# A change to a kernel

A Trainium2 kernel in raw Bass. Each change is traced through the code before it is run; then its result is given, and at the end why.

## The inputs

From the reference program:

~~~python
D_MODEL = 2048
BATCH = 1
SEQ = 512
DEPTH = 1
MEM_LEN = 256
A_HEADS = 6
A_HEAD_DIM = 128
A_KV_RANK = 256
IDX_HEADS = 16
IDX_DIM = 64
TOPK_MAX = 256
Q_BLOCK = 128
B_HEADS = 12
B_KV_HEADS = 2
B_HEAD_DIM = 64
WINDOW = 128
BAND_BLOCK = 128
C_HEADS = 4
C_HEAD_DIM = 128
NUM_BUCKETS = 32
MAX_DISTANCE = 128
EPS = 1e-6
A_WIDTH = A_HEADS * A_HEAD_DIM
B_WIDTH = B_HEADS * B_HEAD_DIM
B_KV_WIDTH = B_KV_HEADS * B_HEAD_DIM
C_WIDTH = C_HEADS * C_HEAD_DIM
N_BRANCH = 3
IN_SIZES = (A_WIDTH, A_KV_RANK, IDX_HEADS * IDX_DIM, IDX_DIM, IDX_HEADS, A_WIDTH,
            B_WIDTH, B_KV_WIDTH, B_KV_WIDTH, B_WIDTH,
            C_WIDTH, C_WIDTH,
            N_BRANCH * D_MODEL)
IN_COLS = sum(IN_SIZES)
HEAD_DIM = 64
MIX_WIDTH = D_MODEL
N_HEADS_A = (MIX_WIDTH // 2) // HEAD_DIM
N_HEADS_B = (MIX_WIDTH // 2) // HEAD_DIM
WIDTH_A = N_HEADS_A * HEAD_DIM
WIDTH_B = N_HEADS_B * HEAD_DIM
IN_WIDTH = 4 * WIDTH_A + 4 * WIDTH_B
T5_MAX_DISTANCE = 1024
GRID_W = 64
NA_ROWS = 8
def setup_inputs(seed=0):
    out = dict(first_inputs(seed))
    for name, value in second_inputs(seed + 1).items():
        if name != "x":
            out[name + "_2"] = value
    return out
def setup_inputs(seed=0):
    import zlib
    import numpy as np
    out = dict(_drawn_inputs(seed))
    spreads = {}
    factors = {'norm_g': 4.299,
     'kv_norm_g': 8.0,
     'idx_k_ln_g': 7.492,
     'idx_k_ln_b': 8.0,
     'q_norm_a': 8.0,
     'k_norm_a': 8.0,
     'q_norm_b': 8.0,
     'k_norm_b': 8.0,
     'sinks_b': 27.52,
     'mem_norm_g': 8.0,
     'q_norm_c': 8.0,
     'k_norm_c': 8.0,
     'gate_bias': 8.0,
     't5_bias_2': 7.757,
     'na_rpb_2': 6.154,
     'ln_bias_2': 2.842}
    for name, (base, spread) in spreads.items():
        noise = np.random.default_rng([zlib.crc32(name.encode()), seed]).standard_normal(out[name].shape)
        drawn = base * np.exp(spread * noise) if base else spread * noise
        out[name] = __import__('jax').numpy.asarray(drawn.astype(out[name].dtype))
    for name, factor in factors.items():
        out[name] = (out[name] * factor).astype(out[name].dtype)
    return out
~~~

## The kernel

This version passes the check below. Parts that the changes do not touch are left out, as marked.

~~~python
from contextlib import ExitStack
import numpy as np
import concourse.bass as bass
from concourse import mybir
F32 = mybir.dt.float32
F32R = mybir.dt.float32r
ACT = mybir.ActivationFunctionType
ALU = mybir.AluOpType
AX = mybir.AxisListType
P = 128
D, T, MEM = 2048, 512, 256
KT = D // P
TB = T // P
GC = 256
CK = 8
# ... lines 16 to 27 left out
G_IQ, G_Q, G_GATE, G_MIX = 8, 12, 20, 28
G_UP, G_WO, G_IN2, G_OUT2 = 52, 60, 68, 100
N_GROUPS = 108
G_S0, G_S1 = G_Q + 2, G_MIX
C_S0 = 2 * G_S0
# ... lines 33 to 73 left out
def constants():
# ... lines 75 to 85 left out
    for half in range(2):
        pick[[32 * half, 64 + 32 * half], half] = 1.0
# ... lines 88 to 97 left out
def build_kernel(nc, wst, xt_in, mem_in, par_in, con_in, pos_in, tab1_in, tab2_in, rpb_in, lng_in, lnb_in, out):
    out_v = out.rearrange("a (b p) d -> (a b) p d", p=P)
    x_d = nc.dram_tensor("x_d", [KT, P, T], F32).ap()
# ... lines 101 to 118 left out
    with ctx:
# ... lines 120 to 124 left out
        def sb_at(name, shape, at, dt=F32):
            return nc.alloc_sbuf_tensor_at(name, shape, dt, offset=at)
        def sem(name):
            return ctx.enter_context(nc.semaphore(name))
        KB = 1024
        W_AT, RA, RB, Y = region(48 * KB), region(64 * KB), region(64 * KB), region(0)
        w_raw = [sb_at(f"w_raw{i}", [P, CK * GC], W_AT + 8 * KB * i) for i in range(2)]
        w_hi = [sb_at(f"w_hi{i}", [P, CK * GC], W_AT + 8 * KB * (2 + i), F32R) for i in range(2)]
        w_lo = [sb_at(f"w_lo{i}", [P, CK * GC], W_AT + 8 * KB * (4 + i), F32R) for i in range(2)]
        act_a = [sb_at(f"act_a{i}", [P, KT, T], RA + 32 * KB * i, F32R) for i in range(2)]
        act_b = [sb_at(f"act_b{i}", [P, KT, T], RB + 32 * KB * i, F32R) for i in range(2)]
        o_raw = sb_at("o_raw", [P, KT, T], RB + 32 * KB)
        x_raw = sb_at("x_raw", [P, KT, T], RB + 32 * KB)
        mem_t = [sb_at(f"mem_t{i}", [P, KT, MEM], RB + 16 * KB * i, F32R) for i in range(2)]
        mem_raw = sb_at("mem_raw", [P, 8, 2 * MEM], Y)
        pos = sb_at("pos", [97, ROW_A + ROW_B + ROW_2], RB)
        rows_1a = sb_at("rows_1a", [HEADS_A, ROW_A], RB + 24 * KB)
        rows_1b = sb_at("rows_1b", [ITEMS_B, 2 * ROW_B], RB + 27 * KB)
# ... lines 143 to 146 left out
        raw_m = w_raw + [sb_at(f"raw_m{i}", [P, CK * GC], RA + 8 * KB * i) for i in range(2)]
        hi_m = w_hi + [sb_at(f"hi_m{i}", [P, CK * GC], RA + 16 * KB + 8 * KB * i, F32R) for i in range(2)]
        lo_m = w_lo + [sb_at(f"lo_m{i}", [P, CK * GC], RA + 48 * KB + 8 * KB * i, F32R) for i in range(2)]
        ik_hi_w = sb_at("ik_hi_w", [P, CK * GC], RB + 8 * KB, F32R)
        ik_lo_w = sb_at("ik_lo_w", [P, CK * GC], RB + 16 * KB, F32R)
        o = 32 * KB
        ckv_t = [sb_at(f"ckv_t{i}", [P, 2, T], RB + o + 4 * KB * i, F32R) for i in range(2)]
        ckv_n = sb_at("ckv_n", [P, TB, 256], RB + o + 8 * KB)
        ckv_f = sb_at("ckv_f", [P, 2, T], RB + o + 12 * KB)
        bkv_n = sb_at("bkv_n", [P, TB, 256], RB + o + 16 * KB)
        kb_n = sb_at("kb_n", [P, TB, 2, 2, 64], RB + o + 20 * KB)
        ik_n = sb_at("ik_n", [P, TB, 80], RB + o + 24 * KB)
        ik_f = sb_at("ik_f", [80, T], RB + o + 26 * KB)
        ik_d = sb_at("ik_d", [P, TB, 2, 64], RB + o + 26 * KB)
        kt_b = sb_at("kt_b", [P, 2, T], RB + o + 12 * KB)
        kt_a = sb_at("kt_a", [P, HEADS_A, T], RB + o)
        mem_kn = sb_at("mem_kn", [P, 2, C_W], Y + 8 * KB)
        mem_vn = sb_at("mem_vn", [P, 2, C_W], Y + 12 * KB)
        k_nat = sb_at("k_nat", [P, TB, A_W], RB)
        v_nat = sb_at("v_nat", [P, TB, A_W], RB + 12 * KB)
        kt_c = sb_at("kt_c", [P, HEADS_C, MEM], RB + o + 20 * KB)
        sq_w = sb_at("sq_w", [P, 1024], RB + o + 28 * KB)
        score = sb_at("score", [P, TB, T], RB)
        qb1 = [sb_at(f"qb1{i}", [P, T], RB + 8 * KB + 2 * KB * i) for i in range(2)]
        kb1 = [sb_at(f"kb1{i}", [P, T], RB + 12 * KB + 2 * KB * i) for i in range(2)]
        vb1 = [sb_at(f"vb1{i}", [P, TB, P], RB + 16 * KB + 2 * KB * i) for i in range(2)]
        gb1 = [sb_at(f"gb1{i}", [P, T], RB + 20 * KB + 2 * KB * i) for i in range(2)]
        iq_hi = [sb_at(f"iq_hi{i}", [P, T], RB + o + 2 * KB * i, F32R) for i in range(2)]
        iq_lo = [sb_at(f"iq_lo{i}", [P, T], RB + o + 2 * KB * (2 + i), F32R) for i in range(2)]
        ik_parts = [sb_at(f"ik_part{i}", [P, T], RB + o + 2 * KB * (4 + i), F32R) for i in range(2)]
        bb1 = [sb_at(f"bb1{i}", [P, 2 * ROW_B - P], RB + 24 * KB + 3 * KB * i) for i in range(2)]
        qkvg = [[sb_at(f"qkvg{i}{c}", [P, T], RA + 2 * KB * (4 * i + c), F32R if c < 2 else F32) for c in range(4)]
                for i in range(2)]
        qk_lo_a = [[sb_at(f"qk_lo_a{i}{c}", [P, T], Y + 2 * KB * (2 * i + c), F32R) for c in range(2)] for i in range(2)]
        qk_lo_n = [[sb_at(f"qk_lo_n{i}{c}", [P, T], RA + (16, 60)[i] * KB + 2 * KB * c, F32R) for c in range(2)] for i in range(2)]
        q_raw = [sb_at(f"q_raw{i}", [P, T], RA + (24, 22)[i] * KB) for i in range(2)]
        b2 = [sb_at(f"b2_{i}", [P, 896], RA + (16, 56)[i // 2] * KB + 3584 * (i % 2)) for i in range(4)]
        nl = [sb_at(f"nl{i}", [P, 8, 64], RA + 24 * KB + 2 * KB * i) for i in range(2)]
        nb = [sb_at(f"nb{i}", [P, 4, 8, 32], (RA + 28 * KB if i < 2 else Y) + 4 * KB * (i % 2)) for i in range(4)]
        v_tok_a = [sb_at(f"v_tok_a{i}", [P, 4, P], RA + 36 * KB + 2 * KB * i) for i in range(2)]
        v_tok_n = [sb_at(f"v_tok_n{i}", [P, 4, 2, P], RA + (40, 36)[i] * KB) for i in range(2)]
        flip = sb_at("flip", [P, 4, 256], Y + 16 * KB)
        flip_a = [flip, sb_at("flip_a1", [P, 4, 256], RA + 40 * KB)]
        flip_n = [flip, sb_at("flip_n1", [P, 4, 256], RA + 56 * KB)]
        prob2_t = [sb_at(f"prob2_t{i}", [P, 4, 256], RA + 48 * KB + 4 * KB * i) for i in range(2)]
        th_2 = sb_at("th_2", [P, 2, T], RA + 44 * KB)
        z = sb_at("z", [P, TB, D], RA)
        ln_g = sb_at("ln_g", [P, D], RA + 32 * KB)
        ln_b = sb_at("ln_b", [P, D], RA + 40 * KB)
        w_hi_x = [sb_at("w_hi_x0", [P, CK * GC], RA + 48 * KB, F32R), sb_at("w_hi_x1", [P, CK * GC], Y, F32R)]
        w_lo_x = [sb_at("w_lo_x0", [P, CK * GC], RA + 56 * KB, F32R), sb_at("w_lo_x1", [P, CK * GC], Y + 8 * KB, F32R)]
        last_hi_w = [w_hi[0], w_hi_x[0], w_hi_x[1], w_hi[1]]
        last_lo_w = [w_lo[0], w_lo_x[0], w_lo_x[1], w_lo[1]]
        stage = [sb_at(f"stage{i}", [P, 2, T], Y + 4 * KB * i) for i in range(2)]
        prob = sb_at("prob", [P, 4, T], Y + 8 * KB)
        prob1_t = sb_at("prob1_t", [P, 4, 256], Y + 16 * KB)
        prob1_tk = [sb_at(f"prob1_tk{i}", [P, 4, P], RB + (30, 62)[i] * KB) for i in range(2)]
        flip_1 = [sb_at(f"flip_1{i}", [P, 4, 256], RB + 52 * KB + 4 * KB * i) for i in range(2)]
        o_st = [sb_at(f"o_st{i}", [P, T], Y + 20 * KB + 2 * KB * i) for i in range(2)]
        rbc = sb_at("rbc", [P, T], Y + 16 * KB)
        rdiag = sb_at("rdiag", [P, TB, P], Y + 18 * KB)
        tr_h = [sb_at(f"tr_h{i}", [P, T], Y + 2 * KB * i) for i in range(4)]
        sq_q = sb_at("sq_q", [P, 2, T], Y + 8 * KB)
        ssq_rows = sb_at("ssq_rows", [P, 256], W_AT + 44 * KB)
# ... lines 211 to 220 stand in the diff
        m_acc = sb_at("m_acc", [P, 2, T], Y + 12 * KB)
        m_tmp = sb_at("m_tmp", [P, 2, T], Y + 16 * KB)
        xr = [sb_at(f"xr{i}", [P, 2, T], Y + 8 * KB + 4 * KB * i) for i in range(2)]
        x1_flip = [sb_at(f"x1_flip{i}", [P, 2, T], Y + 16 * KB + 4 * KB * i) for i in range(2)]
        xw = [sb_at(f"xw{i}", [P, 4, T], Y + 8 * KB + 8 * KB * i) for i in range(2)]
        s0 = Y + 24 * KB
        params = sb_at("params_sb", [P, N_PAR], s0)
        con = sb_at("con", [P, N_CON], s0 + 512)
        s1 = s0 + 512 + 4 * N_CON + 64
        s1 = -(-s1 // 64) * 64
        small_at = [s1]
        def small(name, shape):
            n = 4
            for d in shape[1:]:
                n *= d
            t = sb_at(name, shape, small_at[0])
            small_at[0] += -(-n // 32) * 32
            return t
        tab1 = small("tab1", [97, 18])
        tab2 = small("tab2", [97, 16])
        ssq = small("ssq", [P, 8])
        rstd = small("rstd", [P, 8])
        ssk = small("ssk", [P, 24])
        rsk = small("rsk", [P, 24])
        stats = small("stats", [P, TB, 6])
        st_z = small("st_z", [P, TB, 24])
        mv = small("mv", [P, TB, 2])
        half_b = small("half_b", [P, 48])
        kqg = small("kqg", [P, 3])
        iw = small("iw", [P, TB * 16])
        ik_t = small("ik_t", [P, T])
        ssq_q = small("ssq_q", [P, 128])
        rq = small("rq", [P, 128])
        mx = small("mx", [P, 4, 2])
        nmx = small("nmx", [P, 4, 2])
        rs = small("rs", [P, 4, 2])
        es = small("es", [P, 4, 2])
        neg_sink = small("neg_sink", [P, HEADS_B])
# ... lines 259 to 290 left out
        IQ0 = KT + 1
        pb_s, pe_s, brow_out = sem("bias_psum_and_w_part_used"), sem("bias_copied_and_first_quarter_copied"), sem("brow_out")
# ... lines 293 to 295 left out
        sp_t, sp_c, sp_o = sem("special_transposed"), sem("special_normed"), sem("special_out")
        kv_psum, kv_act, kv_dve = sem("kv_psum"), sem("kv_act"), sem("kv_dve")
        kst_k, kst_v = sem("k_stored"), sem("v_stored")
# ... lines 299 to 301 left out
        pt_used, q1_s, qv_s, q3_read, gc_s = pb_s, pe_s, rows_s, rd_s, rb_s
        X0, SQ0, PB0, ROWS0, RD0 = 16, 12, 6, 2, 1
# ... lines 304 to 327 left out
        x_stored, xq_loaded = ol_s[0:4], ol_s[4:6]
# ... lines 329 to 366 left out
        def rows_t(pe, s, kts, act, banks, first_k=0, last_k=KT - 1):
            for kt in kts:
                for n in range(2):
                    k = CK * s + kt
# ... lines 371 to 373 left out
        def rows_kt(pe, s, kt, act, blocks, width, banks, w):
            k = CK * s + kt
            for b in range(blocks):
                last = mm3(pe, bank[banks[b]][:, 0:width], act[0][:, k, b * P:(b + 1) * P],
                           act[1][:, k, b * P:(b + 1) * P], wt(w_hi[s], kt, 0, width, w),
                           wt(w_lo[s], kt, 0, width, w), start=(k == 0), stop=(k == KT - 1))
            return last
        def group_rows(pe, g, act, blocks, width, banks, w=GC, between=None):
            for s in range(2):
                chunk_ready(pe, 2 * g + s)
                for kt in range(CK):
# ... lines 385 to 402 left out
        def evac_act(step, half):
            return 2 * step + (52 + half)
        def evac_dve(step, half):
            return 2 * step + (28 + half)
# ... lines 407 to 428 left out
        WINDOW_PIECES = [(cb, w, max(32 * w - s, 0), min(32 * w + 32 - s, 32), max(s, 32 * w) % 32)
                         for cb, s in enumerate(BLK_START) for w in range(2) if s < 32 * w + 32 and s + 32 > 32 * w]
# ... lines 431 to 521 left out
        def _(pe):
# ... lines 523 to 527 left out
            def wide_kt(c, kt, act, blocks, banks):
                k = 4 * (c % 4) + kt
                for b in range(blocks):
                    last = mm3(pe, bank[banks[b]][:], act[0][:, k, b * P:(b + 1) * P], act[1][:, k, b * P:(b + 1) * P],
                               wt((hi_m[c % 4] if c < 8 else w_hi[c % 2]), kt, 0, 512, 512),
                               wt((lo_m[c % 4] if c < 8 else w_lo[c % 2]), kt, 0, 512, 512),
                               start=(k == 0), stop=(k == KT - 1))
# ... lines 535 to 604 left out
            def ik_half(c, hi, lo):
                chunk_ready(pe, c)
                for kt in range(CK):
                    k = CK * (c - C_IK) + kt
                    last = mm3(pe, bank[2][0:80, :], wt(hi, kt, 0, 80, 80), wt(lo, kt, 0, 80, 80),
                               act_a[0][:, k, :], act_a[1][:, k, :], start=(k == 0), stop=(k == KT - 1))
# ... lines 611 to 622 left out
            for kind in range(2):
                chunk_ready(pe, C_KVUP + kind)
                for b in range(TB):
# ... lines 626 to 631 left out
                    for half in range(2):
                        for kt in range(2):
                            last = mm3(pe, bank[KV_BANK[u % 2] + half][:, 0:384], ckv_t[0][:, kt, b * P:(b + 1) * P],
                                       ckv_t[1][:, kt, b * P:(b + 1) * P], wt(w_hi[kind], kt, half * 384, 384, A_W),
                                       wt(w_lo[kind], kt, half * 384, 384, A_W), start=(kt == 0), stop=(kt == 1))
# ... lines 637 to 652 left out
            def turn_keys(blocks):
                pe.wait_ge(sp_c, 3)
                for b in blocks:
                    pe.wait_ge(sp_o, 3 + max(b - 1, 0))
# ... lines 657 to 660 left out
            def proj(g, banks, between=None):
                wait_read(g - 2)
                for c in range(2):
                    chunk_ready(pe, 2 * g + c)
                    rows_t(pe, c, range(CK), act_a, banks).then_inc(chunk_used, 1)
                    if c == 0 and between:
                        between()
            def x_part(c, i, h, j):
                k = CK * c + j
                if i in (0, 1, 6):
                    return act_a[h][:, k + (4 if i else 0), 256 * (i == 6):256 * (i == 6) + 256]
                return t_x[c][(3, 0, 1, 2)[i - 2]][h][:, j, :]
            def quarter_group(g, between=None):
                wait_read(g - 2)
                for c in range(2):
                    n = 2 * g + c - C_S0
                    for i in range(7):
# ... lines 678 to 688 left out
                        for j in range(4):
                            for m, (l, r) in enumerate(((0, 0), (1, 0), (0, 1))):
# ... lines 691 to 693 left out
                        last.then_inc(pt_used if i < 6 else chunk_used, 1)
                    if c == 0 and between:
                        between()
            def turn_mem_keys():
                pe.wait_ge(sp_c, 4)
                pe.wait_ge(sp_o, 6)
# ... lines 700 to 704 left out
            def ssq(i, s):
# ... lines 706 to 708 left out
                for half in range(2):
                    for n in range(2):
                        r = 64 * n + 32 * half
                        last = pe.matmul(bank[4][r:r + 32, 0:256], con[:, at:at + 32], sq_q[:, n, 256 * half:256 * half + 256],
# ... lines 713 to 728 left out
            pe.wait_ge(sp_o, 8)
# ... lines 730 to 735 left out
            for g in range(G_GATE + 2, G_S1):
# ... lines 737 to 753 left out
            def idx_units(t, par):
                pe.wait_ge(i_rel, 6 * t + 6)
                for j in range(3):
                    tb = 3 - j
                    for n, (q, k) in enumerate(((iq_hi, 0), (iq_lo, 0), (iq_hi, 1))):
                        for e in range(2):
                            half = slice(64 * e, 64 * e + 64)
                            ins = pe.matmul(bank[2 + 3 * e + j][:, 0:P * (tb + 1)], q[par][half, tb * P:(tb + 1) * P],
                                            ik_parts[k][half, 0:P * (tb + 1)], start=(n == 0), stop=(n == 2))
# ... lines 763 to 781 left out
            def qk(kind, it, k, q, kk):
                tb = tb_of(k)
                if kind == "B":
                    c0 = BAND0(k)
                    for e in range(2):
                        half = slice(64 * e, 64 * e + 64)
                        pe.matmul(logit1(kind, k, e)[:, 256 * (k % 2) + c0:256 * (k % 2) + 256], q[half, tb * P:(tb + 1) * P],
                                  kk[half, (tb - 1) * P + c0:(tb + 1) * P], start=True, stop=True)\
# ... lines 790 to 843 left out
            def up_group(j, first=False):
                for s in range(2):
                    chunk_ready(pe, 2 * j + (2 * G_UP + s))
                    for kt in range(CK):
                        k = CK * s + kt
# ... lines 849 to 859 left out
                        if k == CK - 1:
# ... lines 861 to 863 left out
            def parts_split(pe, k, parts, before):
                for n, (k0, k1) in enumerate(parts):
# ... lines 866 to 890 left out
            def qk2(kind, step, cc, par):
# ... lines 892 to 894 left out
                def keys(t, half):
                    if kind == "A2":
                        return t[half, :]
                    return t[half, :].rearrange("p (r c) -> p r c", c=64)[:, :, BLK_START[cc]:BLK_START[cc] + 32]
                for n, (q, k) in enumerate(((q_h, k_h), (q_l, k_h), (q_h, k_l))):
                    for e in range(2):
                        half = slice(64 * e, 64 * e + 64)
                        ins = pe.matmul(logit_bank(kind, step, cc, e)[:, off:off + w], q[half, c * P:(c + 1) * P], keys(k, half),
# ... lines 903 to 976 left out
            def y_split(pe, k):
                for n, (k0, k1) in enumerate(PARTS_2):
# ... lines 979 to 981 left out
            def out_products(n_out, s, c, kts, blocks):
                for kt in kts:
                    k = CK // 2 * c + kt
                    if n_out == 0:
                        y_split(pe, k)
                    for b in blocks:
                        for n, (l, r) in enumerate(((0, w_hi), (1, w_hi), (0, w_lo))):
                            last = pe.matmul(bank[4 * s + b][:], act_b[l][:, k, b * P:(b + 1) * P],
                                             wt(r[c % 2], kt, 0, 2 * GC, 2 * GC),
                                             start=(k == 0 and n == 0), stop=(k == KT - 1 and n == 2),
# ... lines 992 to 1014 left out
            def out_group(n_out, s):
# ... lines 1016 to 1019 left out
                for c in range(4):
# ... lines 1021 to 1026 left out
                    out_products(n_out, s, c, range(CK // 2), range(2 if early else 0, TB)).then_inc(chunk_used, 1)
# ... lines 1028 to 1030 left out
            for b in range(TB):
# ... lines 1032 to 1037 left out
                for c in range(4):
                    if b == 0:
                        chunk_ready(pe, 2 * G_OUT2 + 12 + c)
                    for kt in range(CK // 2):
                        k = CK // 2 * c + kt
                        for n, (l, r) in enumerate(((0, last_hi_w), (1, last_hi_w), (0, last_lo_w))):
                            last = pe.matmul(dst[:], act_b[l][:, k, b * P:(b + 1) * P], wt(r[c], kt, 0, 2 * GC, 2 * GC),
                                             start=False, stop=(k == KT - 1 and n == 2),
# ... lines 1046 to 1048 left out
        def _(act):
# ... lines 1050 to 1087 left out
            def tr_hi(i):
                act.wait_ge(th_s, i + 1)
                if i == KT // 2:
# ... lines 1091 to 1173 left out
            for b in range(4):
                act.wait_ge(x_stored[b], 64)
# ... lines 1176 to 1189 left out
                act.activation(sq_q[:, 1, :], bank[4 * s + 1][:], ACT.Square).then_inc(ev_act, 1)
            def x_sum_hi(c, n):
                act.wait_ge(xs_t, X0 + 4 * c + n + 1)
                copy(t_x[c][n][0][:], x_raw_t[c][n][:]).then_inc(xs_hi, 1)
            def part_w_hi(c, parts):
                n = c - C_S0
                for i in parts:
                    if i < 3:
                        act.wait_ge(w_loaded[c % 2], 8 * (c - c % 2) - 16)
                    else:
                        act.wait_ge(ws_s, X0 + 4 * n + i - 2)
                    if n == 0:
                        act.wait_ge(chunk_used, c - 1 if i < 4 else c)
                    elif i < 6:
                        act.wait_ge(pt_used, PB0 + 6 * (n - 1) + i + 1)
                    else:
                        act.wait_ge(chunk_used, c)
                    copy(pt_w[i][0][:], w_part(c, i)).then_inc(pt_hi if i < 6 else hi_ready, 1)
            def quarters_first(g):
                summed(g)
                i, s = (g - G_Q) // 2, g % 2
                if g < G_GATE:
                    act.wait_ge(staged_out[s], 16 * i + 48)
                else:
                    act.wait_ge(qssq, 9)
                    act.wait_ge(ev_dve, g - 1)
                copy((stage[s] if g < G_GATE else gate_c)[:, 0, 256:512], quarter(g, 0)).then_inc(q1_s, 1)
            def quarters_out(g):
                if g < G_GATE:
                    act.wait_ge(qssq, g - G_Q + 1)
                    act.wait_ge(ev_dve, g)
                    act.activation(sq_q[:], stage[g % 2][:], ACT.Square).then_inc(ev_act, 1)
                else:
                    act.wait_ge(gc_s, RD0 + g - G_GATE + 1)
                    act.activation(th_g[:], gate_c[:], ACT.Tanh, scale=0.5).then_inc(ev_act, 1)
            split_hi(act, 2 * G_Q + 1, 1)
            for n in range(4):
                x_sum_hi(0, n)
            split_hi(act, 2 * G_Q + 2, 0)
# ... lines 1229 to 1234 stand in the diff
            def mix_out(g, i, par, t0):
                summed(g)
                act.wait_ge(staged_out[par], 8 * (g - par) - 48)
                for n in range(2):
                    act.activation(stage[par][:, n, :], bank[n][:], ACT.Tanh, scale=0.5,
                                   bias=half_b[:, bass.ds(4 * i + (2 * t0 + 2 * par + n), 1)])\
                        .then_inc((mix_h, ev_act)[n], 1)
            def idx_query_hi(i, par):
                act.wait_ge(iq_loaded[par], 16 * i + 16)
                copy(iq_hi[par][:], qb1[par][:]).then_inc(tt_s, 1)
            for g in range(G_S0, G_S1):
                part_w_hi(2 * g + 1, range(7))
                if g + 1 < G_S1:
                    part_w_hi(2 * g + 2, range(6))
# ... lines 1249 to 1255 stand in the diff
                if g + 1 < G_S1:
                    part_w_hi(2 * g + 2, range(6, 7))
                quarters_out(g)
                if g == G_GATE + 1:
                    act.wait_ge(rq_s, 1)
                    act.activation(ssq_q[:], rq[:], ACT.Sqrt).then_inc(rt_s, 1)
            act.wait_ge(ev_dve, G_S1 - 1)
            def idx_act(i, last=False):
                for par in range(2):
                    g, t = 2 * i + (G_MIX + par), 2 * i + par
                    for e in range(2):
                        for j in range(3):
                            ui = 6 * t + (6 + 3 * e + j)
                            w = P * (4 - j)
                            act.wait_ge(i_psum, 6 * t + (7 + 2 * j + e))
                            act.wait_ge(i_acc, ui - 2)
                            act.activation(prob[:, j, 0:w], bank[2 + 3 * e + j][:, 0:w], ACT.Relu).then_inc(i_rel, 1)
                        split_hi(act, 2 * g + (1 + e), 1 - e)
                    if not (last and par):
                        idx_query_hi(i + par, 1 - par)
                    mix_out(g, i, par, 0)
            with act.Fori(0, 3) as i:
                idx_act(i)
            idx_act(3, last=True)
            def exp(kind, it, k, sink=None):
                u = 4 * it + k
                act.wait_ge(m_ready, u + 1)
                if kind == "B":
                    for e in range(2):
                        c0 = 256 * e + BAND0(k)
                        act.activation(prob[:, k, c0:256 * e + 256], prob[:, k, c0:256 * e + 256], ACT.Exp,
                                       bias=nmx[:, k, e:e + 1], accum_out=rs[:, k, e:e + 1])
                    for e in range(2):
                        last = act.activation(es[:, k, e:e + 1], sink[:, e:e + 1], ACT.Exp, bias=nmx[:, k, e:e + 1])
                    last.then_inc(e_ready, 1)
                else:
                    w = width_of(kind, k)
                    act.activation(prob[:, k, 0:w], prob[:, k, 0:w], ACT.Exp, bias=nmx[:, k, 0:1],
# ... lines 1294 to 1424 left out
        def _(dve):
# ... lines 1426 to 1451 left out
            def tr_scale(i):
                dve.wait_ge(rbc_s, 1)
                if i >= 4:
                    dve.wait_ge(tt_s, i - 3)
                    dve.wait_ge(tl_s, i - 3)
                    dve.wait_ge(x_stored[i % 4], 16 * (i // 4))
# ... lines 1458 to 1495 left out
            for i in range(KT):
                if i + 1 < KT:
                    tr_scale(i + 1)
                if i == KT // 2:
# ... lines 1500 to 1512 left out
            for n, (k, q, dim) in enumerate((("k_b", 0, 64), ("k_c", 6, 128), ("k_a", 10, 128))):
# ... lines 1514 to 1571 left out
            def keys_out(blocks):
                for b in blocks:
# ... lines 1574 to 1577 left out
                    scaled(kt_a[:, 4:6, cols], bank[bk + 1][:, 0:256].rearrange("p (h t) -> p h t", t=P), kqg[:, 2:3])\
                        .then_inc(sp_o, 1)
# ... lines 1580 to 1615 left out
            for b in range(4):
                dve.wait_ge(x_stored[b], 64)
# ... lines 1618 to 1622 left out
                    last = scaled(c, c, rsk[:, 6 * b + h:6 * b + h + 1])
            last.then_inc(sp_c, 1)
            dve.wait_ge(sp_t, 3)
            dve.tensor_scalar(ik_t[:], bank[6][:], pcol("ik_g"), pcol("ik_b"), ALU.mult, ALU.add).then_inc(sp_o, 2)
            split_lo(dve, 2 * G_IQ + 4, 0)
            dve.wait_ge(sp_t, 4)
            for kv in range(2):
                last = scaled(kt_b[:, kv, :], bank[4 + kv][:], kqg[:, 0:1])
            last.then_inc(sp_o, 1)
            dve.wait_ge(ev_act, 5)
            sum_sq(mem_kn[:].rearrange("p b (h d) -> p (b h) d", d=P), 8, P)
            means(8, P)
            split_lo(dve, 2 * G_IQ + 5, 1)
            iq_out(G_IQ + 1, 1)
            inverse(5, 8)
            for b in range(2):
                for h in range(HEADS_C):
                    c = mem_kn[:, b, h * P:(h + 1) * P]
                    last = scaled(c, c, rsk[:, 4 * b + h:4 * b + h + 1])
            last.then_inc(sp_c, 1)
            split_lo(dve, 2 * G_IQ + 6, 0)
            keys_out((0, 1))
            split_lo(dve, 2 * G_IQ + 7, 1)
            iq_out(G_IQ + 2, 0)
            split_lo(dve, 2 * G_IQ + 8, 0)
            keys_out((2, 3))
            iq_out(G_IQ + 3, 1)
            def mem_keys_out():
                dve.wait_ge(sp_t, 9)
                for n in range(2):
                    last = scaled(kt_c[:, 2 * n:2 * n + 2, :], bank[4 + n][:].rearrange("p (h t) -> p h t", t=MEM), kqg[:, 1:2])
                last.then_inc(sp_o, 1)
            def q_out(s):
                summed(G_Q + s)
                dve.wait_ge(staged_out[s], 48)
                dve.wait_ge(qsq, s + 1)
                dve.tensor_copy(stage[s][:, 0, :], bank[3 * s][:])
                dve.wait_ge(ev_act, G_Q + s)
                dve.tensor_copy(stage[s][:, 1, :], bank[4 * s + 1][:]).then_inc(ev_dve, 1)
# ... lines 1662 to 1672 stand in the diff
            def x_sum_lo(c, n):
                dve.wait_ge(xs_t, X0 + 4 * c + n + 1)
                dve.wait_ge(xs_hi, SQ0 + 4 * c + n + 1)
                dve.tensor_tensor(t_x[c][n][1][:], x_raw_t[c][n][:], t_x[c][n][0][:].bitcast(F32), ALU.subtract).then_inc(xs_lo, 1)
            def part_w_lo(c, parts):
                for i in parts:
                    if i < 6:
                        dve.wait_ge(pt_hi, SQ0 + 6 * (c - C_S0) + i + 1)
                    else:
                        dve.wait_ge(hi_ready, c + 1)
                    dve.tensor_tensor(pt_w[i][1][:], w_part(c, i), pt_w[i][0][:].bitcast(F32), ALU.subtract)\
                        .then_inc(pt_lo if i < 6 else lo_ready, 1)
            def quarters(g):
                n = g - G_S0
                dst = (stage[g % 2] if g < G_GATE else gate_c)
                p1, left, right = dst[:, 0, 256:512], slice(0, 256), slice(256, 512)
                dve.wait_ge(q1_s, PB0 + n + 1)
                dve.tensor_tensor(dst[:, 0, left], quarter(g, 1), p1, ALU.add)
                dve.tensor_tensor(dst[:, 1, left], quarter(g, 5), p1, ALU.add).then_inc(qv_s, 1)
                dve.wait_ge(qv_s, ROWS0 + 4 * n + 1)
                dve.tensor_tensor(p1, quarter(g, 3), dst[:, 1, left], ALU.add).then_inc(qv_s, 1)
                dve.tensor_tensor(dst[:, 1, right], quarter(g, 4), dst[:, 1, left], ALU.add).then_inc(qv_s, 1)
                dve.wait_ge(qv_s, ROWS0 + 4 * n + 2)
                dve.tensor_tensor(p1, quarter(g, 6), p1, ALU.add).then_inc(q3_read, 1)
                dve.wait_ge(qv_s, ROWS0 + 4 * n + 3)
                dve.tensor_tensor(dst[:, 1, left], dst[:, 1, right], quarter(g, 2), ALU.subtract).then_inc(qv_s, 1)
                dve.wait_ge(qv_s, ROWS0 + 4 * n + 4)
                dve.tensor_tensor(dst[:, 1, right], quarter(g, 3), dst[:, 1, right], ALU.add)\
                    .then_inc(ev_dve if g < G_GATE else gc_s, 1)
            def gate_out(g):
                dve.wait_ge(staged_out[g % 2], 16 * ((g - G_GATE) // 2) + 112)
                dve.wait_ge(ev_act, g)
                dve.scalar_tensor_tensor(out=stage[g % 2][:], in0=th_g[:], scalar=1.0, in1=gate_c[:],
                                         op0=ALU.add, op1=ALU.mult).then_inc(ev_dve, 1)
            def sums_of_squares():
                dve.wait_ge(qssq, 10)
                rows = bank[4][:, 256:512].rearrange("p (b n h c) -> p b n h c", b=2, n=2, h=2)
                means = rq[:].rearrange("p (h b n c) -> p h b n c", b=2, n=2, h=2)
                for h in range(2):
# ... lines 1712 to 1726 left out
            part_w_lo(C_S0, range(7))
# ... lines 1728 to 1731 left out
            for g in range(G_S0, G_S1):
                part_w_lo(2 * g + 1, range(7))
                if g + 1 < G_S1:
                    part_w_lo(2 * g + 2, range(6))
                else:
                    dve.wait_ge(chunk_used, 2 * G_S1 - 1)
                    dve.memset(score[:], 0.0).then_inc(zero_s, 1)
                    dve.wait_ge(pt_used, PB0 + 6 * (2 * G_S1 - 1 - C_S0) + 4)
                    split_lo(dve, 2 * G_S1, 0)
# ... lines 1741 to 1749 left out
                if g + 1 < G_S1:
# ... lines 1751 to 2132 left out
            def rows_out(n_out):
                for c in range(1 if n_out else 4, 5):
                    if 4 * n_out + c < 13:
                        split_lo(dve, 2 * G_OUT2 + 4 * n_out + c, c % 2)
                if n_out == 2:
                    for c in range(13, 16):
                        last_split_lo(c)
                dve.wait_ge(chunk_used, 2 * G_OUT2 + 4 * n_out + 4)
                cols = slice(512 * n_out, 512 * n_out + 512)
                dve.wait_ge(xr_loaded[min(n_out, 1)], 80)
                for b in range(TB):
                    last = dve.scalar_tensor_tensor(out=z[:, b, cols], in0=z[:, b, cols], scalar=ALPHA,
                                                    in1=bank[4 * (n_out % 2) + b][:], op0=ALU.mult, op1=ALU.add)
                last.then_inc(ev_dve, 1)
                dve.wait_ge(ev_dve, EV_DVE_OUT + n_out + 1)
                for b in range(TB):
                    last = dve.bn_stats(st_z[:, b, 6 * n_out:6 * n_out + 6], z[:, b, cols])
                last.then_inc(st_s, 1)
            for n_out in range(3):
                rows_out(n_out)
            dve.wait_ge(ln_loaded, 32)
            for b in range(TB):
                dve.wait_ge(blk_done, b + 1)
                dve.bn_stats(st_z[:, b, 18:24], bank[4 + b][:]).then_inc(st_s, 1)
                dve.wait_ge(st_s, b + 4)
                dve.bn_aggr(mv[:, b, :], st_z[:, b, :]).then_inc(ln_s, 1)
                dve.wait_ge(ln_s, 2 * b + 1)
                dve.tensor_scalar(rsk[:, b:b + 1], mv[:, b, 1:2], LN_EPS, None, ALU.add).then_inc(ln_e, 1)
                dve.scalar_tensor_tensor(out=z[:, b, 0:1536], in0=z[:, b, 0:1536], scalar=mv[:, b, 0:1],
                                         in1=ln_g[:, 0:1536], op0=ALU.subtract, op1=ALU.mult)
                dve.scalar_tensor_tensor(out=z[:, b, 1536:2048], in0=bank[4 + b][:], scalar=mv[:, b, 0:1],
                                         in1=ln_g[:, 1536:2048], op0=ALU.subtract, op1=ALU.mult).then_inc(ln_m, 1)
                dve.wait_ge(rt2_s, b + 6)
                dve.reciprocal(rsk[:, b:b + 1], ssk[:, b:b + 1]).then_inc(ln_s, 1)
                dve.wait_ge(ln_s, 2 * b + 2)
                dve.wait_ge(ln_m, b + 1)
                for c0, c1 in OUT_PIECES[b]:
                    dve.scalar_tensor_tensor(out=z[:, b, c0:c1], in0=z[:, b, c0:c1], scalar=rsk[:, b:b + 1],
                                             in1=ln_b[:, c0:c1], op0=ALU.mult, op1=ALU.add).then_inc(ln_v, 1)
# ... lines 2172 to 2180 stand in the diff
                pool.dma_start(v_d[6 + h, :, 0:256].rearrange("p (b c) -> p b c", c=P),
# ... lines 2182 to 2187 stand in the diff
            for j in range(ITEMS_B):
                pool.dma_start(v_d[j].rearrange("p (b c) -> p b c", c=P),
                               bkv_n[:, :, 64 + 64 * (j // 3):192 + 64 * (j // 3)]).then_inc(kst_v, 16)
            pool.wait_ge(kv_act, 8)
            pool.wait_ge(kv_dve, 8)
            for h in range(HEADS_A):
                pool.dma_start(v_d[10 + h].rearrange("p (b c) -> p b c", c=P),
                               v_nat[:, :, h * P:(h + 1) * P]).then_inc(kst_v, 16)
            def iq_store(g):
                pool.wait_ge(ev_act, g)
                pool.wait_ge(ev_dve, g)
                pool.dma_start(iq_d[2 * (g - G_IQ):2 * (g - G_IQ) + 2].rearrange("n p t -> p n t"), stage[g % 2][:])\
                    .then_inc(staged_out[g % 2], 16)
            pool.wait_ge(pe_s, 6)
            iq_store(G_IQ)
            bias_rows(rows_a, rows_1a[:])
            pool.wait_ge(sp_o, 3)
            for j in range(ITEMS_B):
# ... lines 2206 to 2222 stand in the diff
                s1, s3, s2, s4 = s_sum
                pool.wait_ge(w_loaded[c % 2], 8 * (c - c % 2) - 16)
                for i, (dst, l, r, op) in enumerate(((s1, a21, a22, ALU.add), (s3, a11, a21, ALU.subtract),
                                                     (s2, s1[:], a11, ALU.subtract), (s4, a12, s2[:], ALU.subtract))):
                    if i < 3 and n:
                        pool.wait_ge(pt_lo, SQ0 + 6 * (n - 1) + i + 4)
                    elif n:
                        pool.wait_ge(lo_ready, c)
                    if i >= 2:
                        pool.wait_ge(ws_s, X0 + 4 * n + 2 * i - 3)
                    pool.tensor_tensor(dst[:], l, r, op).then_inc(ws_s, 1)
            def proj_store(g):
                dst, i = (q_d, g - G_Q) if g < G_GATE else (g_d, g - G_GATE)
# ... lines 2236 to 2250 stand in the diff
            w_sums(C_S0)
            w_sums(C_S0 + 1)
            proj_store(G_Q + 1)
            for g in range(G_S0, G_S1):
                for c in (2 * g + 2, 2 * g + 3):
                    if g + 1 < G_S1:
                        w_sums(c)
                if g + 1 == G_S1:
                    pool.wait_ge(chunk_used, 2 * G_S1 - 1)
                    for par in range(2):
                        pool.wait_ge(staged_out[par], 48)
                    for par in range(2):
                        pool.dma_start(qb1[par][:], iq_d[par]).then_inc(iq_loaded[par], 16)
                proj_store(g)
            for s in range(2):
                pool.wait_ge(staged_out[s], 176)
            def mix_store(g, i, par, t0):
                pool.wait_ge(ev_act, g)
                pool.nop(nofuse=True)
                pool.dma_start(mix_d[2 * i + (t0 + par)], stage[par][:].rearrange("p n t -> p (n t)")).then_inc(staged_out[par], 16)
            def load_item(n, par):
                pool.dma_start(qb1[par][:], q_d[n]).then_inc(it_loaded[par], 16)
                pool.dma_start(kb1[par][:], k_d[n]).then_inc(it_loaded[par], 16)
                pool.dma_start(vb1[par][:].rearrange("p a b -> p (a b)"), v_d[n].rearrange("(j a) t -> a j t", j=4)).then_inc(it_loaded[par], 16)
                pool.dma_start(gb1[par][:], g_d[n]).then_inc(it_loaded[par], 16)
            def load_c(n, par):
                pool.dma_start(qb1[par][:], q_d[n]).then_inc(it_loaded[par], 16)
                pool.dma_start(kb1[par][:, 0:MEM], k_d[n, :, 0:MEM]).then_inc(it_loaded[par], 16)
                pool.dma_start(vb1[par][:, 0:2, :].rearrange("p a b -> p (a b)"), v_d[n, :, 0:2 * P].rearrange("(j a) t -> a j t", j=4)).then_inc(it_loaded[par], 16)
                pool.dma_start(gb1[par][:], g_d[n]).then_inc(it_loaded[par], 16)
            def shifted(rows, h, at, width, row_step):
                L = rows.shape[2]
                return bass.AP(rows, at + h * (COPIES * L), [[L - row_step, 8], [L - 1, 16], [1, width]])
            def bias_b(j, par):
                pool.dma_start(bb1[par][:], shifted(rows_b, j, 127, 2 * ROW_B - P, 16)).then_inc(b_loaded[par], 16)
            def bias_a(h, par):
                pool.dma_start(bb1[par][:, 0:T], shifted(rows_a, h, 127, T, 16)).then_inc(b_loaded[par], 16)
            def iq_step(i, par, load=True):
                t = 2 * i + par
# ... lines 2290 to 2297 left out
            pool.wait_ge(brow_out, 64)
# ... lines 2299 to 2486 left out
            for n, (c0, c1) in enumerate(((0, T), (T, 3 * T))):
# ... lines 2488 to 2492 left out
def chunks_of(w):
    n = w.shape[1] // GC
    return w.reshape(2, CK, P, n, GC).transpose(3, 0, 2, 1, 4).reshape(2 * n, P, CK * GC)
def wide_chunks(w):
    n = w.shape[1] // 512
    return w.reshape(4, CK // 2, P, n, 512).transpose(3, 0, 2, 1, 4).reshape(4 * n, P, CK * GC)
def padded(w):
    return np.pad(w, ((0, 0), (0, 0), (0, CK * GC - w.shape[2])))
def weight_stream(a):
# ... lines 2502 to 2504 left out
    ik = np.concatenate([i_k, i_w], 1).reshape(2, CK, P, 80).transpose(0, 2, 1, 3).reshape(2, P, CK * 80)
# ... lines 2506 to 2524 left out
def kernel(**inputs):
# ... lines 2526 to 2529 left out
    arrays = {
        "wst": weight_stream(a), "x_t": a["x"][0].T.reshape(KT, P, T), "mem_t": a["mem"][0].T.reshape(8, 2, P, MEM).transpose(0, 2, 1, 3).reshape(8, P, 2 * MEM), "params": parameters(a),
# ... lines 2532 to 2542 left out
~~~

## The check

Each version is built for the chip and then run in the instruction-level simulator with its race detector on. The run must end, and the outputs must be finite and agree with the reference within bounds. A version can fail by a data race, a semaphore race, a deadlock, NaN or inf, wrong values, a read of memory that it has not written, or a refusal by the build. The simulator fills memory that was never written with NaN and refuses most reads of bytes that still belong to an earlier tile.

## Change 1, to the kernel above

~~~diff
--- before.py
+++ after.py
@@ -211,10 +211,12 @@
         pt_w = [[sb_at(f"pt_w{i}{h}", [P, 4, P], W_AT + at * KB + 2 * KB * h, F32R) for h in range(2)]
                 for i, at in enumerate(SLOT_KB)]
         s_sum = [sb_at(f"s_sum{i}", [P, 4, P], Y + 16 * KB + 2 * KB * i) for i in range(4)]
-        t_x = [[[sb_at(f"t_x{i}{n}{h}", [P, 4, 256], RB + 32 * KB * i + 8 * KB * n + 4 * KB * h, F32R) for h in range(2)]
+        X_HOMES = ((3, 4, 5, 6, 7), (3, 4, 6, 7, 5))
+        x_home = lambda name, i, u, dt=F32: sb_at(f"{name}{i}{u}", [P, 4, 256], RB + 32 * KB * i + 4 * KB * u, dt)
+        x_raw_q = [[x_home("x_raw_q", i, u) for u in X_HOMES[i][0:4]] for i in range(2)]
+        x_raw_t = [[x_home("x_raw_t", i, u) for u in (0, 1, 2)] + [x_raw_q[i][3]] for i in range(2)]
+        t_x = [[[x_home("t_xh", i, X_HOMES[i][n if n < 3 else 4], F32R), x_home("t_xl", i, n if n < 3 else X_HOMES[i][3], F32R)]
                 for n in range(4)] for i in range(2)]
-        x_raw_q, x_raw_t = [[[sb_at(f"{name}{i}{n}", [P, 4, 256], RB + 32 * KB * i + 8 * KB * n + 4 * KB * h) for n in range(4)]
-                             for i in range(2)] for h, name in enumerate(("x_raw_q", "x_raw_t"))]
         gate_c = sb_at("gate_c", [P, 2, T], Y + 8 * KB)
         th_g = sb_at("th_g", [P, 2, T], Y + 12 * KB)
         mixg = sb_at("mixg", [P, 3, 2, T], Y)
@@ -1229,6 +1231,8 @@
             split_hi(act, 2 * G_Q + 3, 1)
             q_out(0)
             for n in range(4):
+                if n == 3:
+                    act.wait_ge(kst_k, 256)
                 x_sum_hi(1, n)
             part_w_hi(C_S0, range(7))
             q_out(1)
@@ -1249,7 +1253,7 @@
                 else:
                     act.wait_ge(pt_used, PB0 + 6 * (2 * G_S1 - 1 - C_S0) + 2)
                     split_hi(act, 2 * G_S1, 0)
-                    act.wait_ge(pt_used, PB0 + 6 * (2 * G_S1 - 1 - C_S0) + 5)
+                    act.wait_ge(pt_used, PB0 + 6 * (2 * G_S1 - 1 - C_S0) + 6)
                     copy(ik_parts[0][:], ik_t[:]).then_inc(tt_s, 1)
                     idx_query_hi(0, 0)
                 quarters_first(g)
@@ -1662,11 +1666,11 @@
             def x_sums(c):
                 (b11, b12, b22, b21), (t1, t3, t2, t4) = x_raw_q[c], x_raw_t[c]
                 dve.wait_ge(xq_loaded[c], 64)
+                if c:
+                    dve.wait_ge(kst_k, 192)
                 dve.tensor_tensor(t1[:], b12[:], b11[:], ALU.subtract).then_inc(xs_t, 1)
                 dve.tensor_tensor(t3[:], b22[:], b12[:], ALU.subtract).then_inc(xs_t, 1)
                 dve.wait_ge(xs_t, X0 + 4 * c + 1)
-                if c:
-                    dve.wait_ge(kst_k, 256)
                 dve.tensor_tensor(t2[:], b22[:], t1[:], ALU.subtract).then_inc(xs_t, 1)
                 dve.wait_ge(xs_t, X0 + 4 * c + 3)
                 dve.tensor_tensor(t4[:], t2[:], b21[:], ALU.subtract).then_inc(xs_t, 1)
@@ -2172,9 +2176,11 @@
         @block.gpsimd
         def _(pool):
             pool.memset(warm[:], 0.0).then_inc(warm_s, 1)
-            for i in range(KT):
+            def x_store(i):
                 pool.wait_ge(th_s, i + 1)
                 pool.dma_start(x_d[i], tr_h[i % 4][:]).then_inc(x_stored[i % 4], 16)
+            for i in range(4):
+                x_store(i)
             pool.wait_ge(ev_act, 5)
             pool.wait_ge(ev_dve, 6)
             for h in range(HEADS_C):
@@ -2182,6 +2188,8 @@
                                mem_vn[:, :, h * P:(h + 1) * P]).then_inc(kst_v, 16)
             for n, done in enumerate(staged_out + o_out + x1_out + y_out + flip_stored + prob1_loaded):
                 pool.dma_start(first_d[n:n + 1, :], con_in[n:n + 1, 0:16]).then_inc(done, 16)
+            for i in range(4, KT):
+                x_store(i)
             def bias_rows(dst, src):
                 pool.dma_start(dst.ap(), src.unsqueeze(1).to_broadcast(list(dst.shape))).then_inc(brow_out, 16)
             pool.wait_ge(ev_dve, 7)
@@ -2206,17 +2214,27 @@
                 pool.dma_start(k_d[j], kt_b[:, j // 3, :]).then_inc(kst_k, 16)
             iq_store(G_IQ + 1)
             bias_rows(rows_b, rows_1b[:])
+            def x_quarters(c, ns):
+                for n in ns:
+                    k, half = ((0, 0), (0, 1), (1, 1), (1, 0))[n]
+                    a = CK * c + 4 * k
+                    pool.dma_start(x_raw_q[c][n][:], x_d[a:a + 4, :, 256 * half:256 * half + 256].rearrange("n p t -> p n t"))\
+                        .then_inc(xq_loaded[c], 16)
+            for b in range(4):
+                pool.wait_ge(x_stored[b], 64)
+            pool.wait_ge(kst_v, 256)
+            pool.wait_ge(kst_k, 96)
+            x_quarters(1, range(3))
+            pool.wait_ge(brow_out, 32)
+            x_quarters(0, range(4))
             iq_store(G_IQ + 2)
             bias_rows(rows_2d, rows_2[:])
+            pool.wait_ge(sp_o, 5)
+            x_quarters(1, range(3, 4))
             pool.wait_ge(sp_o, 7)
             for h in range(HEADS_A):
                 pool.dma_start(k_d[10 + h], kt_a[:, h, :]).then_inc(kst_k, 16)
             iq_store(G_IQ + 3)
-            def x_quarters(c):
-                for n, k, half in ((1, 0, 1), (0, 0, 0), (2, 1, 1), (3, 1, 0)):
-                    a = CK * c + 4 * k
-                    pool.dma_start(x_raw_q[c][n][:], x_d[a:a + 4, :, 256 * half:256 * half + 256].rearrange("n p t -> p n t"))\
-                        .then_inc(xq_loaded[c], 16)
             def w_sums(c):
                 n = c - C_S0
                 a11, a12, a21, a22 = w_quarters(c)
@@ -2236,15 +2254,10 @@
                 pool.wait_ge(ev_act, g)
                 pool.wait_ge(ev_dve, g)
                 pool.dma_start(dst[2 * i:2 * i + 2].rearrange("n p t -> p n t"), stage[g % 2][:]).then_inc(staged_out[g % 2], 16)
-            pool.wait_ge(kst_v, 256)
             pool.wait_ge(brow_out, 48)
-            for b in range(4):
-                pool.wait_ge(x_stored[b], 64)
-            x_quarters(0)
-            pool.wait_ge(kst_k, 192)
-            x_quarters(1)
             bias_rows(rows_n, rpb_in.rearrange("h r c -> h (r c)"))
             pool.wait_ge(sp_o, 8)
+            pool.wait_ge(kst_k, 192)
             for h in range(HEADS_C):
                 pool.dma_start(k_d[6 + h, :, 0:256], kt_c[:, h, :]).then_inc(kst_k, 16)
             proj_store(G_Q)
~~~

### Trace

1. The hunks, in order.
- Hunk 1 re-homes `x_raw_q`, `x_raw_t` and `t_x` in 4 KiB units u at RB + 32 KB·i + 4 KB·u, with `X_HOMES` for i = 0 and 1.
- Hunk 2 (ACT) adds `kst_k >= 256` before `x_sum_hi(1, 3)`.
- Hunk 3 (ACT) raises a `pt_used` wait before `copy(ik_parts[0][:], ik_t[:])` from +5 to +6.
- Hunk 4 (DVE) moves the `kst_k` wait in `x_sums(1)` to before t1, at 192 instead of 256.
- Hunk 5 (Pool) splits the `x_store` loop into 4 and 12, around the v_d stores of `mem_vn` and the `first_d` DMAs.
- Hunk 6 (Pool) issues the `x_quarters` loads earlier, in parts.
- Hunk 7 (Pool) drops the old loads and waits, and puts `kst_k >= 192` before the `kt_c` stores.

2. Homes for i = 0, base RB. b11, b12, b22, b21 are units 3, 4, 5, 6. t1, t3, t2 are units 0, 1, 2, and t4 is `x_raw_q[0][3]`, unit 6, in place over b21. Hi parts: n=0 unit 3, n=1 unit 4, n=2 unit 5, n=3 unit 7. Lo parts: units 0, 1, 2, 6, each in place over its raw sum. For i = 1, base RB+32 KB: b11, b12, b22, b21 are units 3, 4, 6, 7; t1, t3, t2 are 0, 1, 2; t4 is unit 7; hi units 3, 4, 6, 5; lo units 0, 1, 2, 7. No unit is held twice among the final eight, and all end at 64 KB in region RB.

3. In-place hazards. Does hi n=0 overwrite b11 (unit 3) before t1 has read it? `x_sum_hi` waits `xs_t >= X0+4c+1`, which t1 increments after reading b12 and b11. t3 = b22−b12 is the only other reader of b12; hi n=1 goes to unit 4 after xs_t +2. t2 reads b22 and t1 (unit 0). hi n=2 goes to b22's unit after xs_t +3. t3's b22 read precedes that count.
Does lo n=0 overwrite t1 before t2 reads it? Both are on DVE, t2 is issued earlier, and lo waits xs_hi; for n=2, lo over unit 2 must follow t4's read of t2. If all x_sums(c) precede the x_sum_lo, DVE's own `xs_t` +3 wait before t4 covers t2's read of t1; for n=2 the waits reach only +3, so only issue order stands behind t4's read of t2. t4 waits xs_t +3 then writes over b21, element by element with in1 = out, the same address: legal for `tensor_tensor`. The wait on hi n=2 is xs_t +3 while t4 reads t2 and b21, not b22: fine. hi n=3 is in unit 7 / unit 5, not over a quarter.

4. Increment order of `xs_t`: t1, t3, t2, t4 on one in-order engine; t1's value wait at X0+4c+1 is met by t1 alone. Unchanged.

5. `xq_loaded[c]`: four DMAs each add 16, so 64 per c, and DVE waits for 64. For c=1 three come early and the fourth after `sp_o >= 5`; the final value is unchanged, and only the full value is waited for. The semaphores are `ol_s[4:6]`, whose uses before and after do not change count.

6. What stood in units 3..6 at RB (12 to 28 KB)? `v_nat` is RB+12..24 KB; `k_nat` RB..12 KB; `rows_1a` RB+24..27; `rows_1b` RB+27 onward; `ik_hi_w`, `ik_lo_w` RB+8..24 KB; `pos` at RB. x_quarters(0) writes 12..28 KB after `kst_v >= 256` and `brow_out >= 32`. kst_v: 4 (`mem_vn`) + 6 (ITEMS_B as 12 heads/2) + 6 (HEADS_A) = 16 DMAs = 256, so v_nat has been read out. `brow_out >= 32` covers the rows_1a and rows_1b reads, the first two bias_rows. `rows_2` stands at a left-out place; the old wait 48 preceded x_quarters(0). rows_2's home is in the omitted lines 143 to 146. It could be after rows_1b. rows_1b has [ITEMS_B, 2·ROW_B] words; `bb1` has 2·ROW_B − P words in 3 KB, so 2·ROW_B is at most 896 words = 3584 B, and rows_1b ends at about 30.5 KB. Loads end at 28 KB. rows_2 after rows_1b is thus not touched by the loads, and hi n=3 in unit 7 (28..32 KB) is written on ACT after `xq_loaded[0]`.

7. Can hi n=3 for c=0, unit 7, or t1, t3 and t2 in units 0..2 (0..12 KB) meet rows_2's DMA read? x_sums(0) used to wait implicitly for `brow_out >= 48`, through loads issued after it. Now the loads follow only 32, so unit 7 is written after 32 plus other waits. ACT reaches `x_sum_hi(0, 3)` after `split_hi(act, 2*G_Q+1, 1)`. That copy follows the last index groups. If rows_2 lies in 28..32 KB, its broadcast read by `bias_rows(rows_2d, rows_2[:])` is issued after iq_store(G_IQ+2), and no printed wait orders it before hi n=3. Its placement is decided in left-out lines 143 to 146. The new text deliberately puts `brow_out >= 32` ahead and leaves 48 for rows_n; the address is unseen, so this stays open.

8. Units 0..2 at RB: `k_nat` (RB..12 KB). t1, t3, t2 for c=0 are written on DVE after q-side work. PE reads k_nat in `turn_keys`; the DVE x_sums come after `keys_out((2,3))`, which waits for turned blocks (its lines are partly left out, but it consumes the last bank of block 3). So k_nat's reads are finished. Units 3..6 load does not touch k_nat.

9. Homes at RB+32 KB, i = 1. Units: 0 is `ckv_t`/`kt_a` 0..4; kt_a is [6, 512] words = 12 KB, units 0..2. Unit 3 is 12..16: `ckv_f` and `kt_b` (2·512·4 = 4 KB). Unit 4 is 16..20: `bkv_n`. Unit 5 is 20..24: `kb_n`, `kt_c` (4·256·4 = 4 KB). Unit 6 is 24..28: `ik_n` (24 to 25.25), `ik_f`/`ik_d` 26..28. Unit 7 is 28..32: `sq_w`.

10. x_quarters(1, range(3)) writes units 3, 4, 6. Unit 3: kt_b is read by the six k_d stores; `kst_k >= 96` = 6·16 covers all six, provided these are kst_k's first (mem keys and kt_a are issued later). Unit 4: bkv_n read by kst_v stores, 256. bkv_n's first 128 columns are key material, read into kb_n before kt_b existed. Unit 6: `ik_n`/`ik_d`. ik_d is turned by PE under sp_t 3, bank[6] read into ik_t, sp_o +2 taking it to 2 before kt_b's 3. Pool waited for `sp_o >= 3`, and DVE's sp_o steps are in order, so ik_d is dead. ik_n's columns 64..79 feed `iw`, whose copy is in left-out lines, on an engine not shown; DVE's norm of ik runs before sp_o. The old 1-unit loads came later. Open only in that detail.

11. Unit 7: n=3 waits `sp_o >= 5`. sp_o: 2 (ik_t), 3 (kt_b), then keys_out for blocks 0..3 gives 4, 5, 6, 7 if one per block, with mem_keys_out 8. That matches `sp_o >= 7` before kt_a stores and `sp_o >= 8` before kt_c. sq_w's last use is the squares behind `sum_sq(mem_kn, 8, P)`, issued on DVE before `sp_c` for mem keys and before keys_out((0, 1)); an in-order, completed later increment at 5 follows it. With the wait, safe.

12. x_sums(1) writes units 0..2 over kt_a. `kst_k >= 192` = 6 + 6 DMAs. Could the count be met by a kt_c store before a kt_a store has landed? The Trainium skill warns that DMAs finish in no issue order. Pool now holds `kst_k >= 192` before issuing kt_c, so exactly twelve have been issued at that point. Closed. The same for 96: the kt_a stores are issued after the wait.

13. hi n=3 for c=1 writes unit 5 over kt_c. ACT waits `kst_k >= 256` = 16 DMAs. Does PE need hi of c=1 before kt_c can be turned? `turn_mem_keys` waits `sp_o >= 6`, sp_c 4; mem_keys_out is on DVE in lines 1512 onward/1672+, partly hidden. In the old code DVE itself waited for 256 within x_sums(1), so mem_keys_out preceded that on DVE. Now ACT waits at x_sum_hi(1, 3) after q_out(0); Pool's kt_c stores need sp_o 8 (before x_sums(1) on DVE), brow_out 48 and kst_k 192, none of which needs ACT past this point. kst_k 192 rests on sp_o 7 and on Pool's waits before it. No cycle. DVE x_sum_lo(1, 3) waits for ACT, which is later.

14. Pool order: previously x_quarters were issued after iq_store(G_IQ+3). Now Pool waits x_stored 64 per slot before iq_store(G_IQ+2). All 16 stores are issued earlier on, so they land. `kst_v >= 256` is issued earlier as well. `brow_out >= 32` is in range. `sp_o >= 5` before iq_store(G_IQ+3): keys_out block 1 depends on DVE `iq_out(G_IQ+2, 0)`? DVE runs keys_out((0,1)) before iq_out(G_IQ+2), so block 1 gives 5 without it. The old code waited sp_o 7 at the same place before iq_store(G_IQ+3), stronger. But iq_store(G_IQ+2) needs DVE iq_out(G_IQ+2,0), after keys_out((0,1)): no cycle.

15. Hunk 5: x_store i waits `th_s >= i+1`, and the v_d stores of mem_vn wait ev_act 5, ev_dve 6. tr_scale(i), i ≥ 4, waits `x_stored[i % 4] >= 16*(i//4)`; x_store(0..3) are issued before the ev waits, so i = 4..7 proceed. For tr_scale(8), x_store(4) must be issued, which now waits behind `ev_act >= 5` and `ev_dve >= 6`. Are these produced before the transposed loop? mem_vn is at Y+12 KB and tr_h at Y+0..8 KB; `tr_hi` and the DVE loop have a special step at `i == KT // 2` = 8 in left-out lines. DVE executes `tr_scale(i + 1)` first: at i=7 it calls tr_scale(8), before the i==8 step. If ev_dve reached 6 only at that step, DVE would block at tr_scale(8) on x_stored[0] ≥ 32.

16. Where do ev_act 5 and ev_dve 6 come from? DVE waits `ev_act >= 5` before mem_kn's squares, and Pool later waits `ev_dve >= 7` before bias work on ckv/bkv. `ev` counts by group below G_IQ = 8 match special groups; mem K and V are groups in the stream. The memory groups use `mem_t` in RB (0..32 KB), while x_raw is at RB+32 KB and mem_raw at Y. Does mem work precede the x transposition? act_b's upper half overlaps x_raw, and mem_t is filled first; wide_kt takes chunks c < 8 with hi_m, which live in RA, the place of act_a. act_a is written by the x split, so the memory chunks 0..7 in RA must have been multiplied before act_a is filled there. hi_m[2..3] cover RA+16..32 KB and lo_m[2..3] cover RA+48..64 KB; act_a[0] kt 8..15 is RA+16..32 KB and act_a[1] kt 8..15 is RA+48..64 KB. The split's step at i == KT//2 is therefore the point where the upper halves become free, so memory products may end in the middle of the loop.

17. Does that make a cycle? tr_scale(8) needs x_store(4) complete, needing ev_act 5 and ev_dve 6, which are evacuations of memory rows by ACT and DVE. If those evacuations stand in the loop's `i == KT // 2` step, DVE at i=7 stops inside tr_scale(8). If they precede the loop, nothing blocks. Lines 1458 to 1495 and 1500 to 1512 are left out, so the site is unseen. The diff keeps exactly four stores ahead, where tr_h has four slots; the `first_d` increments of staged_out also now precede x stores 4 on. The mem rows land in Y+8..16 KB, and mem_raw at Y is 8·512·4 = 16 KB, so they do not meet tr_h in Y+0..8. The mem norm's wait `ev_act >= 5` comes much later on DVE, which says nothing of the site. The printed lines show no cycle, only the possibility.

18. Hunk 3: ik_parts[0] is at RB+32+8 KB, i.e. 40..42 KB = unit 2 of i=1, and iq_hi[0] is unit 0. Unit 2 now holds lo of n=2 instead of a hi/lo of n=1. `x_part` i = 2..5 use t_x[c] indices 3, 0, 1, 2, so n=2 is read last at i=5. PE increments pt_used after each i < 6, so part 5 done is count +6. Units 0 (lo n=0, i=3) are freed by +4; iq_hi also follows the +6. Correct. `score` (RB..8 KB) units 0, 1 of c=0, memset after chunk_used 2·G_S1−1, i.e. c=0 finished. qb1 loads at RB+8..12 KB follow the same. DVE's iq_lo (units 1, RB+36..40: lo n=1, i=4) is written in left-out lines 1741 to 1749; the printed `pt_used +4` stands directly before split_lo. If the omitted iq_lo write comes after ACT's tt_s for iq_hi, it follows +6, and it must, as it subtracts iq_hi. ik_parts[1] (42..44, unit 2) likewise subtracts ik_parts[0].

19. Weighing. The homes, in-place updates, kst_k/kst_v counts and part releases agree. The open items are rows_2's address, the site of the memory evacuations and step 10's detail, the `iw` copy. The riskiest new access is hi n=3 of c=1 over kt_c, closed by `act.wait_ge(kst_k, 256)`. The forecast leans to a pass, with deadlock at tr_scale(8) or a race on rows_2 as the residual risks.

Verdict before the run: it passes the check (chance of passing: 66 in 100).

### Result

The version passed the check. It also gave the right result on a Trainium2 chip.

## Why change 1 passed

A near version failed with a semaphore race:

~~~text
SemaphoreRace: DVE (I-13478) waits for semaphore $172 k_stored >= 192, which can be met by Pool (I-17527) (incremented it to 112), Pool (I-17528) (incremented it to 128), Pool (I-17529) (incremented it to 144), Pool (I-17530) (incremented it to 160), Pool (I-17531) (incremented it to 176), Pool (I-17532) (incremented it to 192) and also by Pool (I-17531) (incremented it to 176), Pool (I-17532) (incremented it to 192), Pool (I-17539) (incremented it to 208), Pool (I-17540) (incremented it to 224), Pool (I-17541) (incremented it to 240), Pool (I-17542) (incremented it to 256): on hardware the wait may pass after either.
~~~

From that version to this one:

~~~diff
--- before.py
+++ after.py
@@ -1254,5 +1254,5 @@
                     act.wait_ge(pt_used, PB0 + 6 * (2 * G_S1 - 1 - C_S0) + 2)
                     split_hi(act, 2 * G_S1, 0)
-                    act.wait_ge(pt_used, PB0 + 6 * (2 * G_S1 - 1 - C_S0) + 5)
+                    act.wait_ge(pt_used, PB0 + 6 * (2 * G_S1 - 1 - C_S0) + 6)
                     copy(ik_parts[0][:], ik_t[:]).then_inc(tt_s, 1)
                     idx_query_hi(0, 0)
@@ -2258,4 +2258,5 @@
             bias_rows(rows_n, rpb_in.rearrange("h r c -> h (r c)"))
             pool.wait_ge(sp_o, 8)
+            pool.wait_ge(kst_k, 192)
             for h in range(HEADS_C):
                 pool.dma_start(k_d[6 + h, :, 0:256], kt_c[:, h, :]).then_inc(kst_k, 16)
~~~

The easiest break is the moved DVE wait. `x_sums(1)` now writes t1, t3 and t2 over `kt_a` after `dve.wait_ge(kst_k, 192)`. That count is meant as six `kt_b` stores plus six `kt_a` stores, at 16 each, but four `kt_c` stores raise the same semaphore.

The old Pool code held 192 before `x_quarters(1)`, ahead of the `kt_c` stores. That wait went with the moved block, and `pool.wait_ge(kst_k, 192)` before the `kt_c` loop restores it, so no `kt_c` increment can stand in for a `kt_a` one.

The near version lacks this line. Its message shows 192 met by I-17527 to I-17532, or by I-17531 and I-17532 with I-17539 to I-17542. By the stores' order and counts, the first six are likely `kt_a` and the last four `kt_c`. In the second case four `kt_a` stores are not counted, and parts of them on another DMA engine may still be reading what DVE overwrites. The rule comes from the message; the Trainium skill's DMA page agrees that DMAs issued by one engine, which may be spread over several DMA engines, are not ordered in completion.

The other differing line, +6, holds ACT until part i = 5 has read `t_x[1][2]`; its lo half shares bytes with `ik_parts[0]`. The near version's message does not show that fault: its own effect was not run.

The trace in hindsight. The forecast was right. Step 12 decided it: exactly twelve stores are issued before Pool's 192 wait, the point the near version fails on. Step 18 correctly recounts +6.

Step 16 is false in "chunks c < 8 with hi_m, which live in RA": `raw_m`, `hi_m` and `lo_m` each begin with the two `W_AT` buffers, so only entries 2 and 3, four of the eight chunks, are in RA. The step's later ranges are right. Its "bias work on ckv/bkv" is also wrong: `pool.wait_ge(ev_dve, 7)` stands directly before the `v_d` stores of `bkv_n`.

Step 17 is false where it counts `mem_raw` among what does not meet `tr_h`: 16 KB at Y covers the whole of `tr_h` in Y..Y+8 KB. Only `mem_kn` and `mem_vn`, at Y+8..16 KB, stay clear of it.

Steps 7, 16 and 17 rested on left-out lines and stayed open: the address of `rows_2` and the site of the memory evacuations. The pass settles that no race or deadlock follows there. Steps 8, 10, 11 and 13 also leaned on unseen call order or last uses.

To carry over. When a block of DMA loads is moved earlier, list the waits that go with it, and check whether a threshold on a shared DMA semaphore still has only the intended stores issued before it is met.
